# A change to a kernel

A Trainium2 kernel in raw Bass. Each change is traced through the code before it is run; then its result is given, and at the end why.

## The inputs

From the reference program:

~~~python
D_MODEL = 1024
BATCH = 1
SEQ = 256
DEPTH = 2
DEC_BATCH = 1
DEC_SEQ = 64
PAST_LEN = 128
CHUNK = 64
WINDOW = 128
HEAD_DIM = 64
SWA_HEADS = 8
SWA_KV_HEADS = 2
FOX_HEADS = 8
D_FF = 2816
CONV_W = 3
ROPE_THETA = 10000.0
Q_BLOCK = 128
LN_EPS = 1e-5
NEG = -1e30
ALPHA = (2.0 * DEPTH) ** 0.25
BETA = (8.0 * DEPTH) ** -0.25
SWA_Q = SWA_HEADS * HEAD_DIM
SWA_KV = SWA_KV_HEADS * HEAD_DIM
FOX_W = FOX_HEADS * HEAD_DIM
SIZES = [SWA_Q, SWA_KV, SWA_KV, FOX_W, FOX_W, FOX_W, FOX_HEADS, D_MODEL, D_MODEL]
SPLIT_AT = [int(v) for v in np.cumsum(SIZES)[:-1]]
D_IN = int(sum(SIZES))
V_COLS = [(SWA_Q + SWA_KV, SWA_Q + 2 * SWA_KV), (SWA_Q + 2 * SWA_KV + 2 * FOX_W, SWA_Q + 2 * SWA_KV + 3 * FOX_W)]
SCALE = HEAD_DIM ** -0.5
kernel_name = 'hybrid_swa_sink_fox_convffn_stream_step'
_drawn_inputs = setup_inputs
def setup_inputs(seed: int = 0) -> dict:
    key = jax.random.key(seed)
    ks = jax.random.split(key, 32)
    f32 = jnp.float32
    nrm = lambda k, shape, s: jax.random.normal(k, shape, f32) * s
    swa_rows = min(WINDOW, PAST_LEN)
    col_scale = jnp.ones((D_IN,), f32)
    for lo, hi in V_COLS:
        col_scale = col_scale.at[lo:hi].set(BETA)
    return {
        'x_prompt': nrm(ks[0], (BATCH, SEQ, D_MODEL), 1.0),
        'x_sample': nrm(ks[1], (DEC_BATCH, DEC_SEQ, D_MODEL), 1.0),
        'cache_swa_k': nrm(ks[2], (DEPTH, DEC_BATCH, swa_rows, SWA_KV_HEADS, HEAD_DIM), 1.0),
        'cache_swa_v': nrm(ks[3], (DEPTH, DEC_BATCH, swa_rows, SWA_KV_HEADS, HEAD_DIM), 1.0),
        'cache_fox_k': nrm(ks[4], (DEPTH, DEC_BATCH, PAST_LEN, FOX_HEADS, HEAD_DIM), 1.0),
        'cache_fox_v': nrm(ks[5], (DEPTH, DEC_BATCH, PAST_LEN, FOX_HEADS, HEAD_DIM), 1.0),
        'cache_fox_logf': jax.nn.log_sigmoid(1.0 + nrm(ks[6], (DEPTH, DEC_BATCH, PAST_LEN, FOX_HEADS), 1.0)),
        'state_conv': nrm(ks[7], (DEPTH, DEC_BATCH, CONV_W - 1, D_FF), 1.0),
        'w_in': nrm(ks[8], (DEPTH, D_MODEL, D_IN), D_MODEL ** -0.5) * col_scale,
        'b_f': 1.0 + nrm(ks[9], (DEPTH, FOX_HEADS), 0.1),
        'attn_sink': nrm(ks[10], (DEPTH, SWA_HEADS), 0.1),
        'w_pa': nrm(ks[11], (DEPTH, SWA_Q, D_MODEL), SWA_Q ** -0.5),
        'w_pb': nrm(ks[12], (DEPTH, FOX_W, D_MODEL), FOX_W ** -0.5),
        'w_o': nrm(ks[13], (DEPTH, D_MODEL, D_MODEL), D_MODEL ** -0.5) * BETA,
        'ln1_g': 1.0 + nrm(ks[14], (DEPTH, D_MODEL), 0.02),
        'ln1_b': nrm(ks[15], (DEPTH, D_MODEL), 0.02),
        'w_gate': nrm(ks[16], (DEPTH, D_MODEL, D_FF), D_MODEL ** -0.5),
        'w_up': nrm(ks[17], (DEPTH, D_MODEL, D_FF), D_MODEL ** -0.5) * BETA,
        'conv_w': nrm(ks[18], (DEPTH, CONV_W, D_FF), CONV_W ** -0.5),
        'conv_b': nrm(ks[19], (DEPTH, D_FF), 0.01),
        'w_down': nrm(ks[20], (DEPTH, D_FF, D_MODEL), D_FF ** -0.5) * BETA,
        'ln2_g': 1.0 + nrm(ks[21], (DEPTH, D_MODEL), 0.02),
        'ln2_b': nrm(ks[22], (DEPTH, D_MODEL), 0.02),
    }
def setup_inputs(seed=0):
    import zlib
    import numpy as np
    out = dict(_drawn_inputs(seed))
    spreads = {}
    factors = {'cache_fox_k': 4.098,
     'cache_fox_v': 2.743,
     'cache_fox_logf': 8.0,
     'state_conv': 3.173,
     'attn_sink': 64.0,
     'conv_b': 35.562}
    for name, (base, spread) in spreads.items():
        noise = np.random.default_rng([zlib.crc32(name.encode()), seed]).standard_normal(out[name].shape)
        drawn = base * np.exp(spread * noise) if base else spread * noise
        out[name] = __import__('jax').numpy.asarray(drawn.astype(out[name].dtype))
    for name, factor in factors.items():
        out[name] = (out[name] * factor).astype(out[name].dtype)
    return out
~~~

## The kernel

This version passes the check below. Parts that the changes do not touch are left out, as marked.

~~~python
from contextlib import ExitStack
import numpy as np
import concourse.bass as bass
from concourse import mybir
P = 128
F32, F32R, BF16 = mybir.dt.float32, mybir.dt.float32r, mybir.dt.bfloat16
ALU = mybir.AluOpType
ACT = mybir.ActivationFunctionType
AX = mybir.AxisListType
DM, TP, TS, DEPTH, PAST = 1024, 256, 64, 2, 128
HD, DFF, CONV = 64, 2816, 3
CHUNK = 64
ALPHA = (2.0 * DEPTH) ** 0.25
SCALE = HD ** -0.5
# ... lines 15 to 18 left out
KC = DM // P
FT = DFF // P
KEYS = TOK + PAST
KV = 10
NH = 8
PAIRS = 8
C_QA, C_KA, C_VA, C_QB, C_KB, C_VB, C_F, C_GA, C_GB = 0, 512, 640, 768, 1280, 1792, 2304, 2312, 3336
P_STATE, P_CW, P_CB = 0, 2 * FT, 5 * FT
P_LN1G = 6 * FT
P_LN1B, P_LN2G, P_LN2B = P_LN1G + KC, P_LN1G + 2 * KC, P_LN1G + 3 * KC
P_ALL = P_LN1G + 4 * KC
# ... lines 30 to 33 left out
CB_ID, CB_FOX, CB_SWA, CB_SMP, CB_SEL, CB_SELS = 0, 128, 512, 896, 1088, 1088 + NH * P
CB_ALL = CB_SELS + 4 * P
SLOTS = 4
def unit_list():
# ... lines 38 to 43 left out
    units += [("pab", o, KC) for o in range(KC)] + [("wo", o, KC) for o in range(KC)]
    for j in range(FT):
        units += [("gate", j, KC), ("up", j, KC)]
    for o in range(KC):
        units += [("down", o, 0), ("down", o, 1), ("down", o, 2)]
    assert len(units) % SLOTS == 0
    return units
UNITS = unit_list()
NU = len(UNITS)
AHEAD = 3
DOWN_CHUNKS = [(0, 8), (8, 15), (15, FT)]
AT = {u[:2] + ((u[2],) if u[0] == "down" else ()): n for n, u in enumerate(UNITS) if u}
GROUPED = {AT[("forget", 0)]: 3, AT[("gate", 0)]: 3}
def unit_dmas(u):
    return {"qa": 2, "pab": 3}.get(UNITS[u][0], 1)
def credit(u):
    n = 1
    while u + n < NU and UNITS[u + n] is None:
        n += 1
    return n
TILES = []
for _u in UNITS:
    if _u is None:
        continue
    if _u[0] == "pab":
# ... lines 69 to 77 left out
    kind, i = tile
    return AT[("pab", i)] if kind in ("pa", "pb") else AT[("down", i, 2)] if kind == "down" else AT[tile]
SCHEDULE = {}
def at_unit(u, *step):
    SCHEDULE.setdefault(u, []).append(step)
TOP = -1
# ... lines 84 to 116 left out
for _u in range(TOP, NU):
    for _s, _i in SCHEDULE.get(_u, []):
# ... lines 119 to 123 left out
FROM_SHIFTED = 3
FIRST = KC
while len(USES) % 4:
    USES.append(None)
USE = {u: n for n, u in enumerate(USES) if u}
# ... lines 129 to 135 stand in the diff
    f[:, CF_ID:CF_ID + P] = np.eye(P)
    for m in range(P):
        f[m + 32 if m % 64 < 32 else m - 32, CF_ROT + m] = -1.0 if m % 64 < 32 else 1.0
    f[:, CF_MEAN:CF_MEAN + P] = 1.0 / DM
    half = HD // 2
    inv = (1.0 / (np.float32(THETA) ** (np.arange(half, dtype=np.float32) / np.float32(half)))).astype(np.float32)
    pos = np.concatenate([np.arange(TP), PAST + np.arange(TS)]).astype(np.float32)
    ang = (pos[None, :] * inv[np.arange(P) % half][:, None]).astype(np.float32)
# ... lines 144 to 164 left out
def build(nc, A, O):
    (y_prompt, y_sample, p_swa_k, p_swa_v, p_fox_k, p_fox_v, p_logf, p_conv,
     s_swa_k, s_swa_v, s_fox_k, s_fox_v, s_logf, s_conv) = O
    with ExitStack() as ctx:
        def sb(name, shape, dt=F32):
            return ctx.enter_context(nc.sbuf_tensor(name, shape, dt))
        def sem(name):
            return ctx.enter_context(nc.semaphore(name))
        raw = sb("raw", [P, SLOTS, KC * P])
        w_hi = sb("w_hi", [P, SLOTS, KC, P], F32R)
        w_lo = sb("w_lo", [P, SLOTS, KC, P], F32R)
        xT = sb("xT", [P, KC, TOK])
        act_hi = sb("act_hi", [P, KC, TOK], F32R)
# ... lines 178 to 190 left out
        gates = sb("gates", [P, 2 * KC, TOK])
        kcache = sb("kcache", [P, 5 * P])
        vcache = sb("vcache", [P, 5 * P])
# ... lines 194 to 197 left out
        par = sb("par", [P, P_ALL])
# ... lines 199 to 221 left out
        rden = sb("rden", [P, PAIRS, 5])
# ... lines 223 to 226 left out
        tails = sb("tails", [P, 4 * FT])
        tails_t = sb("tails_t", [4 * FT, P])
        merged_a = probs_t[:].rearrange("p a b -> p (a b)")[:, 0:2 * TOK].rearrange("p (a b) -> p a b", a=2)
        vectors = probs[:].rearrange("p a b -> p (a b)").rearrange("p (k t) -> p k t", t=TOK)
        shift, sum_q, sum_sq, mean_q, mean_sq, spread = [vectors[:, k, :] for k in range(6)]
        rstd = roped_b
        eps_t, warm = sb("eps_t", [P, 1]), sb("warm", [P, 1])
        xin = gates[:].rearrange("p a b -> p (a b)")[:, 0:3 * DM].rearrange("p (t d) -> p t d", t=3)
        bank = [ctx.enter_context(nc.psum_tensor(f"bank{i}", [P, 512], F32)) for i in range(8)]
        id32, rot = cf[:, CF_ID:CF_ID + P], cf[:, CF_ROT:CF_ROT + P]
        mean_w = cf[:, CF_MEAN:CF_MEAN + P]
        cos, sin = cf[:, CF_COS:CF_COS + TOK], cf[:, CF_SIN:CF_SIN + TOK]
        id16 = cb[:, CB_ID:CB_ID + P]
        cb_wide = kv[:].rearrange("p a b -> p (a b)")[:, 0:CB_ALL]
        masks_in, masks_ready = sem("masks_in"), sem("masks_ready")
        tables_in = sem("tables_in")
# ... lines 243 to 249 stand in the diff
        a_gated, b_gated = sem("a_gated"), sem("b_gated")
        spare_done = sem("spare_done")
        cache_turned, logf_turned = sem("cache_turned"), sem("logf_turned")
        params_ready = sem("params_ready")
        x_copied = sem("x_copied")
        x_hi_made, x_split = sem("x_hi_made"), sem("x_split")
        z_ready, log_ready, logf_ready, f_ready = sem("z_ready"), sem("log_ready"), sem("logf_ready"), sem("f_ready")
        roped = sem("roped")
        kv_turned = sem("kv_turned")
        max_ready, exp_done, sink_done, probs_ready = (sem("max_ready"), sem("exp_done"), sem("sink_done"),
                                                       sem("probs_ready"))
        turned_act, turned_dve = sem("turned_act"), sem("turned_dve")
        o_hi_made, o_split = sem("o_hi_made"), sem("o_split")
        m_ready, m_hi_made, m_split = sem("m_ready"), sem("m_hi_made"), sem("m_split")
        r_ready, shift_ready, shifted, squared = sem("r_ready"), sem("shift_ready"), sem("shifted"), sem("squared")
        summed, mean_copied, var_ready = sem("summed"), sem("mean_copied"), sem("var_ready")
        mean_squared = sem("mean_squared")
        centred = sem("centred")
        spread_ready, scaled = sem("spread_ready"), sem("scaled")
        history_set, gate_copied, conv_begun, conv_done = (sem("history_set"), sem("gate_copied"), sem("conv_begun"),
# ... lines 270 to 276 stand in the diff
        set_once = sem("set_once")
        act_chain, dve_chain = sem("act_chain"), sem("dve_chain")
        gate_pass = sem("gate_pass")
        def n(l, k, per):
            return l * per + k
# ... lines 282 to 306 left out
        Y_BANKS = bank[4:7] + bank[0:3]
# ... lines 308 to 317 left out
        def _(sp):
            sp.dma_start(cf[:, 0:CF_COS], A["const_f"][:, 0:CF_COS]).then_inc(matrices_in, 16)
            for half in range(2):
                cols = slice(half * DM // 2, (half + 1) * DM // 2)
                sp.dma_start(xin[:, 0:2, cols],
                             A["x_prompt"][0].rearrange("(t p) d -> p t d", p=P)[:, :, cols]).then_inc(x_in[half], 16)
                sp.dma_start(xin[0:TS, 2, cols], A["x_sample"][0][:, cols]).then_inc(x_in[half], 16)
            def columns(w, l, c0, width=P):
                return w[l].rearrange("(c p) e -> p c e", p=P)[:, :, c0:c0 + width]
            def small_inputs(l):
                def load(dst, src):
                    sp.dma_start(dst, src).then_inc(inputs_in, 16)
                sp.wait_ge(o_split, n(l, 1, PAIRS))
                sp.sem_inc(gate_pass, 1)
                load(rows_a[0:2 * FT, :], A["state_conv"][l, 0].rearrange("r (j p) -> (r j) p", p=P))
                load(rows_a[2 * FT:5 * FT, :], A["conv_w"][l].rearrange("r (j p) -> (r j) p", p=P))
                load(rows_b[0:FT, :], A["conv_b"][l].rearrange("(j p) -> j p", p=P))
                for k, name in enumerate(("ln1_g", "ln1_b", "ln2_g", "ln2_b")):
                    load(rows_b[FT + k * KC:FT + (k + 1) * KC, :], A[name][l].rearrange("(j p) -> j p", p=P))
# ... lines 337 to 349 stand in the diff
                    slot = u % SLOTS
                    sp.wait_ge(lo_made, unit_n(l, u + 1))
                    sp.sem_inc(gate_pass, 1)
                    flat = raw[:, slot, :]
                    dst = flat.rearrange("p (c e) -> p c e", e=P)
                    if kind == "qa":
                        for g in range(2):
                            sp.dma_start(dst[:, :, g * HD:(g + 1) * HD],
                                         columns(A["w_in"], l, C_QA + (i + 4 * g) * HD, HD)).then_inc(landed[slot], 16)
                    elif kind == "pab":
                        wa = A["w_pa"][l].rearrange("(g t p) e -> g p t e", g=2, p=HD)
# ... lines 361 to 363 left out
                        sp.dma_start(dst[:, 4:8, :], columns(A["w_pb"], l, i * P)).then_inc(landed[slot], 16)
                    elif kind == "down":
                        k0, k1 = DOWN_CHUNKS[c]
                        sp.dma_start(dst[:, 0:k1 - k0, :],
                                     columns(A["w_down"], l, i * P)[:, k0:k1, :]).then_inc(landed[slot], 16)
                    else:
                        w, c0 = {"ka": ("w_in", C_KA), "va": ("w_in", C_VA), "kb": ("w_in", C_KB),
                                 "vb": ("w_in", C_VB), "qb": ("w_in", C_QB), "ga": ("w_in", C_GA), "forget": ("w_in", C_F),
                                 "gb": ("w_in", C_GB), "wo": ("w_o", 0), "gate": ("w_gate", 0),
                                 "up": ("w_up", 0)}[kind]
# ... lines 374 to 385 stand in the diff
                pool.wait_ge(wait_sem, value)
                pool.sem_inc(gate_pass, 1)
            pool.wait_ge(x_in[1], 32)
            pool.dma_start(cf[:, CF_COS:CF_ALL], A["const_f"][:, CF_COS:CF_ALL]).then_inc(tables_in, 16)
            pool.dma_start(cb_wide, A["const_b"]).then_inc(masks_in, 16)
            pool.wait_ge(masks_in, 16)
            nc.gpsimd.tensor_copy(cb[:], cb_wide).then_inc(masks_ready, 1)
            with pool.Fori(0, DEPTH) as l:
                keep = PAST - TS
                pool.dma_start(s_swa_k[l, 0, 0:keep], A["cache_swa_k"][l, 0, TS:PAST]).then_inc(stored, 16)
                pool.dma_start(s_swa_v[l, 0, 0:keep], A["cache_swa_v"][l, 0, TS:PAST]).then_inc(stored, 16)
                passed(logf_turned, n(l, 1, 1))
                pool.dma_start(p_logf[l, 0].rearrange("(t p) h -> p t h", p=P), logf_t[:, 0:2, :]).then_inc(logf_stored, 16)
                pool.dma_start(s_logf[l, 0], logf_t[0:TS, 2, :]).then_inc(logf_stored, 16)
                def store_kv(dst_p, dst_s, f0, nf, window_only):
                    cols = slice(f0 * P, (f0 + nf) * P)
                    if window_only:
                        pool.dma_start(dst_p[l, 0].rearrange("t h d -> t (h d)"), kv[:, 1, cols]).then_inc(kv_stored, 16)
                        pool.dma_start(dst_s[l, 0, keep:PAST].rearrange("t h d -> t (h d)"),
                                       kv[0:TS, 2, cols]).then_inc(kv_stored, 16)
                    else:
                        pool.dma_start(dst_p[l, 0].rearrange("(t p) h d -> p t (h d)", p=P),
                                       kv[:, 0:2, cols]).then_inc(kv_stored, 16)
                        pool.dma_start(dst_s[l, 0].rearrange("t h d -> t (h d)"),
                                       kv[0:TS, 2, cols]).then_inc(kv_stored, 16)
# ... lines 411 to 422 left out
            pool.wait_ge(kv_stored, 16 * STORES_KV * DEPTH)
            pool.wait_ge(logf_stored, 32 * DEPTH)
            pool.wait_ge(conv_stored, 32 * DEPTH)
            pool.wait_ge(stored, 32 * DEPTH)
        @block.tensor
        def _(pe):
# ... lines 429 to 443 left out
            def products(out, slot, n_chunks, hi, lo, k0, begin, end, ready=None, c0=0):
                for c in range(n_chunks):
# ... lines 446 to 450 left out
                    mm = pe.matmul(out, wl, hi[:, k0 + c, :], start=False, stop=end and c == n_chunks - 1)
                return mm
            def group(l, u0, count):
                pe.wait_ge(lo_made, unit_n(l, u0 + count) + SLOTS)
                split_n = KC if UNITS[u0][0] == "gate" else 0
                outs = [bank[TILE[UNITS[u][:2]] % 4][:, 0:TOK] for u in range(u0, u0 + count)]
                for c in range(KC):
                    pe.wait_ge(x_hi_made, n(l, split_n + c + 1, 2 * KC))
                    for k, out in enumerate(outs):
                        slot = (u0 + k) % SLOTS
                        pe.matmul(out, w_hi[:, slot, c, :], act_hi[:, c, :], start=c == 0, stop=False)
                        pe.matmul(out, w_lo[:, slot, c, :], act_hi[:, c, :], start=False, stop=False)
                    pe.wait_ge(x_split, n(l, split_n + c + 1, 2 * KC))
                    for k, out in enumerate(outs):
                        mm = pe.matmul(out, w_hi[:, (u0 + k) % SLOTS, c, :], act_lo[:, c, :], start=False,
                                       stop=c == KC - 1)
                        if c == KC - 1:
                            mm.then_inc(unit_used, 1)
            def unit(l, u):
# ... lines 470 to 476 stand in the diff
                    if fresh:
                        pe.wait_ge(fresh[0], fresh[1](k))
                if kind == "pab":
                    for part, k0 in (("pa", 0), ("pb", 4)):
                        out = claim_tile(l, (part, i))
                        mm = products(out[:, 0:TOK], slot, 4, o_hi, o_lo, k0, True, True, ready, c0=k0)
                elif kind == "down":
                    k0, k1 = DOWN_CHUNKS[c]
                    out = claim_tile(l, ("down", i)) if c == 0 else bank[TILE[("down", i)] % 4]
                    mm = products(out[:, 0:TOK], slot, k1 - k0, h_hi, h_lo, k0, c == 0, c == 2, ready)
                else:
                    out = claim_tile(l, (kind, i))
                    mm = products(out[:, 0:TOK], slot, KC, act_hi, act_lo, 0, True, True, ready)
                mm.then_inc(unit_used, credit(u))
            def done(mm):
                mm.then_inc(spare_done, 1)
            def turned(out, src):
                rows, cols = src.shape
                if cols == P:
                    return pe.transpose(out, src, id32[0:rows, 0:rows])
                return pe.matmul(out, src, id32[0:rows, 0:rows], start=True, stop=True)
            def settled():
                pe.sem_inc(gate_pass, 1)
            def step(l, kind, i):
# ... lines 501 to 504 left out
                elif kind == "cache" and i == 0:
                    pe.wait_ge(inputs_in, 16 * n(l, LANDED_INPUTS, LANDED_INPUTS))
                    b = claim(l, ("cache", 0))
                    for t in range(4):
                        mm = turned(b[:, t * P:(t + 1) * P], kcache[:, (t + 1) * P:(t + 2) * P])
# ... lines 510 to 520 left out
                elif kind == "logft":
# ... lines 522 to 524 left out
                    for t in range(3):
                        w = P if t < 2 else TS
                        mm = turned(b[0:w, t * NH:(t + 1) * NH], logf[:, t * P:t * P + w])
                    done(mm)
                elif kind == "kv":
# ... lines 530 to 536 left out
                    for t in range(3):
                        w = P if t < 2 else TS
                        mm = turned(b[0:w, t * P:(t + 1) * P], src[:, t * P:t * P + w])
# ... lines 540 to 542 left out
                elif kind == "turn":
                    pe.wait_ge(probs_ready, n(l, i + 1, PAIRS))
                    pr = probs[:, i % 2, :]
                    for hd in range(2):
                        b = claim(l, (f"t{hd}", i))
                        for k in range(3):
                            c0 = 3 * P * hd + k * P
                            mm = turned(b[:, k * P:(k + 1) * P], pr[:, c0:c0 + P])
# ... lines 551 to 574 left out
            def scores(l, p):
# ... lines 576 to 594 left out
                for hd, b in enumerate(outs):
# ... lines 596 to 599 left out
                    done(pe.matmul(b[:, 0:3 * P], id16, cb[:, mask:mask + 3 * P], start=False, stop=True))
                b = claim(l, ("s2", p))
                settled()
                for hd in range(2):
                    rows = slice(hd * HD, (hd + 1) * HD)
                    mm = pe.matmul(b[rows, 0:TS + PAST], qT[rows, p, TP:TOK], k[rows, TP:KEYS],
                                   start=True, stop=not fox)
                if fox:
                    pe.matmul(b[:, 0:TS + PAST], cb[0:72, CB_SELS + (p - 4) * P:CB_SELS + (p - 3) * P],
                              fparts[:, 3 * P:3 * P + TS + PAST], start=False, stop=False)
                    mm = pe.matmul(b[:, 0:TS + PAST], id16, cb[:, CB_SMP:CB_SMP + TS + PAST], start=False, stop=True)
# ... lines 611 to 616 stand in the diff
                b = claim(l, ("o", p))
                settled()
                f = 6 + p - 4 if fox else 1
                sample = P
                steps = [(lambda v, vc: kv[:, 0, v], lambda hd: probs_t[:, hd, 0:P], 0, P, True, True),
                         (lambda v, vc: kv[:, 0, v], lambda hd: probs_t[:, hd, P:2 * P], P, TP, False, False),
                         (lambda v, vc: kv[:, 1, v], lambda hd: probs_t[:, hd, 2 * P:3 * P], P, TP, False, True),
                         (lambda v, vc: vcache[:, vc], lambda hd: probs_t[:, 2, hd * TS:(hd + 1) * TS], TP, TOK, False,
                          False),
                         (lambda v, vc: kv[0:TS, 2, v],
                          lambda hd: probs_t[0:TS, 2, sample + hd * TS:sample + (hd + 1) * TS], TP, TOK, False, True)]
                for values_of, probs_of, c0, c1, start, stop in steps:
                    for hd in range(2):
# ... lines 630 to 632 left out
                        mm = pe.matmul(b[rows, c0:c1], values_of(v, vc), probs_of(hd), start=start, stop=stop,
                                       skip_group_check=True)
                done(mm)
            pe.wait_ge(matrices_in, 16)
            for o in range(KC):
                if o % (KC // 2) == 0:
                    pe.wait_ge(x_in[2 * o // KC], 32)
                if o >= 4:
                    pe.wait_ge(x_copied, o - 3)
                for t in range(3):
                    w = P if t < 2 else TS
# ... lines 644 to 666 stand in the diff
            chain = [0]
            def link(ins):
                chain[0] += 1
                ins.then_inc(act_chain, 1)
                act.wait_ge(act_chain, chain[0])
            def hi_part(l, u):
                kind, _, c = UNITS[u]
# ... lines 674 to 677 left out
                sc.copy(w_hi[:, slot, :, :].rearrange("p c e -> p (c e)")[:, 0:w],
                        raw[:, slot, 0:w]).then_inc(hi_made, credit(u))
# ... lines 680 to 682 left out
            def after(l, u):
                kind, i, c = UNITS[u]
                if kind == "forget":
                    b = tile_wait(l, ("forget", 0))
                    act.wait_ge(inputs_in, 16 * n(l, LANDED_INPUTS, LANDED_INPUTS))
                    sc.activation(fz[:], b[0:NH, 0:TOK], ACT.Identity, bias=b_f[:]).then_inc(copied, 1)
                elif kind in ("qa", "qb"):
                    b = tile_wait(l, (kind, i))
                    sc.activation(qT[:, i + (4 if kind == "qb" else 0), :], b[:, 0:TOK], ACT.Copy,
                                  scale=SCALE).then_inc(copied, 1)
                elif kind == "kb":
                    b = tile_wait(l, (kind, i))
                    sc.copy(kT[:, 1 + i, 0:TOK], b[:, 0:TOK]).then_inc(copied, 1)
                elif kind in ("ka", "va", "vb"):
                    b = tile_wait(l, (kind, i))
                    k = 0 if kind == "ka" else value_stage(1 if kind == "va" else 6 + i)
                    if kind == "vb":
                        back = ("kv", 6 + i - 2) if i >= 2 else ("kv", 1)
                        act.wait_ge(spare_done, spare(l, back)[1])
                        act.wait_ge(roped, n(l, 1, 5))
                    sc.copy(stage[:, k, :], b[:, 0:TOK]).then_inc(copied, 1)
                elif kind in ("ga", "gb"):
                    b = tile_wait(l, (kind, i))
                    sc.activation(gates[:, i + (KC if kind == "gb" else 0), :], b[:, 0:TOK], ACT.Tanh,
                                  scale=0.5).then_inc(copied, 1)
                elif kind == "gate":
                    b = tile_wait(l, ("gate", i))
# ... lines 710 to 713 left out
                    sc.copy(e[:, 4 + TP:4 + TOK], b[:, TP:TOK]).then_inc(copied, 1)
# ... lines 715 to 717 left out
                    sc.activation(conv[:, i % 2, :], e[:, 2:4 + TOK], ACT.Identity,
                                  bias=par[:, P_CB + i:P_CB + i + 1],
                                  scale=par[:, P_CW + 2 * FT + i:P_CW + 2 * FT + i + 1]).then_inc(conv_begun, 1)
# ... lines 721 to 744 left out
            def step(l, kind, i):
                if kind == "logf":
                    act.wait_ge(copied, n(l, COPIED[("forget", 0)], N_COPIED))
                    link(sc.activation(fe[:], fz[:], ACT.Abs))
                    link(sc.activation(fe[:], fe[:], ACT.Exp, scale=-1.0))
                    sc.activation(fe[:], fe[:], ACT.Ln, bias=1.0).then_inc(log_ready, 1)
                elif kind == "scores":
                    pr = probs[:, i % 2, :]
                    for g, (key, c0, w) in enumerate(GROUPS):
                        b, v = spare(l, (f"s{key}", i))
                        src = b[:, c0:c0 + w]
                        if g == 0:
                            act.wait_ge(max_ready, n(l, i + 1, PAIRS))
                            if i >= 2:
                                act.wait_ge(spare_done, spare(l, ("t2", i - 2))[1])
                        at = 3 * P * key + c0
                        ins = sc.activation(pr[:, at:at + w], src, ACT.Exp, bias=nmax[:, i, g:g + 1],
                                            accum_out=den[:, i, g:g + 1])
                        if g in (1, 3, 4):
                            ins.then_inc(exp_done, 1)
                    if i < 4:
                        sc.activation(sink_e[:, i, :], sink_e[:, i, :], ACT.Exp).then_inc(sink_done, 1)
                elif kind == "turn":
                    if i > 0:
                        act.wait_ge(spare_done, spare(l, ("o", i - 1))[1])
                    b, v = spare(l, ("t0", i))
                    act.wait_ge(spare_done, v)
                    sc.copy(probs_t[:, 0, :], b[:, 0:3 * P]).then_inc(turned_act, 1)
                    b, v = spare(l, ("t2", i))
                    act.wait_ge(spare_done, v)
                    sc.copy(probs_t[:, 2, 0:P], b[:, 0:P])
                    sc.copy(probs_t[0:TS, 2, P:2 * P], b[0:TS, P:2 * P]).then_inc(turned_act, 1)
                elif kind == "values":
                    b, v = spare(l, ("o", i))
                    act.wait_ge(spare_done, v)
                    sc.copy(o_hi[:, i, :], b[:, 0:TOK]).then_inc(o_hi_made, 1)
                elif kind == "shift":
                    b, v = spare(l, ("shift", i))
                    act.wait_ge(spare_done, v)
                    sc.activation(shift, b[:, 0:TOK], ACT.Copy, scale=float(KC)).then_inc(shift_ready, 1)
                elif kind == "root":
                    sc.activation(warm[:], eps_t[:], ACT.Sqrt)
                elif kind == "norm":
                    b, v = spare(l, ("mean", i))
                    act.wait_ge(spare_done, v)
                    sc.activation(mean_sq, b[:, 0:TOK], ACT.Square).then_inc(mean_squared, 1)
                    sc.copy(mean_q, b[:, 0:TOK]).then_inc(mean_copied, 1)
# ... lines 792 to 803 stand in the diff
                sc.copy(act_hi[:, o, :], xT[:, o, :]).then_inc(x_hi_made, 1)
            for u in range(AHEAD):
                hi_part(0, u)
            with act.Fori(0, DEPTH) as l:
                act.wait_ge(x_hi_made, KC * (2 * l + 1))
# ... lines 809 to 811 left out
                for kind, i in SCHEDULE[TOP]:
                    step(l, kind, i)
                for u in range(NU):
                    if u + AHEAD >= NU:
                        with act.If(l < DEPTH - 1):
                            hi_part(l + 1, u + AHEAD - NU)
                    elif UNITS[u + AHEAD]:
                        hi_part(l, u + AHEAD)
                    if AT[("pab", 0)] < u <= AT[("wo", 0)]:
                        merged_hi(l, u - 1 - AT[("pab", 0)])
                    if u in SQUARES_AT:
                        square(l, *SQUARES_AT[u])
                    if UNITS[u]:
# ... lines 825 to 830 stand in the diff
            chain = [0]
            def link(ins):
                chain[0] += 1
                ins.then_inc(dve_chain, 1)
                dve.wait_ge(dve_chain, chain[0])
# ... lines 836 to 845 left out
            def after(l, u):
                kind, i, c = UNITS[u]
                if kind == "pab":
# ... lines 849 to 853 left out
                    ve.scalar_tensor_tensor(ma, g, 1.0, b[:, 0:TOK], ALU.add, ALU.mult).then_inc(a_gated, 1)
                    b = tile_wait(l, ("pb", i))
                    gb = gates[:, KC + i, :]
                    ve.scalar_tensor_tensor(gb, gb, 1.0, b[:, 0:TOK], ALU.add, ALU.mult).then_inc(b_gated, 1)
                    dve.wait_ge(b_gated, n(l, i + 1, KC))
                    ve.tensor_tensor(ma, ma, gb, ALU.add).then_inc(m_ready, 1)
# ... lines 860 to 863 left out
                elif kind == "gate":
# ... lines 865 to 875 left out
                    ve.scalar_tensor_tensor(cv, e[:, 0:2 + TOK], par[:, P_CW + i:P_CW + i + 1], cv, ALU.mult,
                                            ALU.add).then_inc(conv_done, 1)
# ... lines 878 to 894 left out
            def norm_tile(l, kind, norm, o):
                for k in {3: (1,), 4: (2, 3)}.get(o, (o - 1,) if o > 4 else ()):
# ... lines 897 to 900 left out
                    ins = ve.tensor_tensor(sum_sq, gates[:, KC, :] if k == 1 else sum_sq, gates[:, KC + k, :], ALU.add)
# ... lines 902 to 930 left out
            def step(l, kind, i):
# ... lines 932 to 979 left out
                elif kind == "rope":
# ... lines 981 to 989 left out
                    ve.tensor_tensor(out, roped_a[:], roped_b[:], ALU.add).then_inc(roped, 1)
                elif kind == "kv":
                    b, v = spare(l, ("kv", i))
                    dve.wait_ge(spare_done, v)
# ... lines 994 to 996 left out
                    ve.tensor_copy(kv[0:TS, 2, i * P:(i + 1) * P], b[0:TS, 2 * P:3 * P]).then_inc(kv_turned, 1)
                elif kind == "scores":
                    for g, (key, c0, w) in enumerate(GROUPS):
                        b, v = spare(l, (f"s{key}", i))
                        if g in (0, 2, 4):
                            dve.wait_ge(spare_done, v)
                        ins = ve.tensor_reduce(nmax[:, i, g:g + 1], b[:, c0:c0 + w], AX.X, ALU.max, negate=True)
                    if i < 4:
# ... lines 1005 to 1007 left out
                        ins = ve.tensor_tensor(sink_e[:, i, :], sink5[:, i, :], nmax[:, i, :], ALU.add)
                    ins.then_inc(max_ready, 1)
                elif kind == "soften":
                    dve.wait_ge(exp_done, n(l, 3 * i + 3, 3 * PAIRS))
# ... lines 1012 to 1015 left out
                    for g, (key, c0, w) in enumerate(GROUPS):
                        pr = probs[:, i % 2, 3 * P * key + c0:3 * P * key + c0 + w]
                        ins = ve.tensor_scalar(pr, pr, rden[:, i, g:g + 1], None, ALU.mult)
                    ins.then_inc(probs_ready, 1)
                elif kind == "turn":
                    if i > 0:
                        dve.wait_ge(spare_done, spare(l, ("o", i - 1))[1])
                    b, v = spare(l, ("t1", i))
                    dve.wait_ge(spare_done, v)
                    ve.tensor_copy(probs_t[:, 1, :], b[:, 0:3 * P]).then_inc(turned_dve, 1)
                elif kind == "values":
                    b, v = spare(l, ("o", i))
                    dve.wait_ge(o_hi_made, n(l, i + 1, PAIRS))
                    ve.tensor_tensor(o_lo[:, i, :], b[:, 0:TOK], o_hi[:, i, :].bitcast(F32),
                                     ALU.subtract).then_inc(o_split, 1)
                elif kind == "norm":
                    dve.wait_ge(mean_squared, n(l, i + 1, 2))
                    b, v = spare(l, ("square", i))
                    dve.wait_ge(spare_done, v)
                    ve.tensor_tensor(spread, b[:, 0:TOK], mean_sq, ALU.subtract).then_inc(var_ready, 1)
                    def centre(o):
# ... lines 1037 to 1062 stand in the diff
                    dve.wait_ge(rows_free, n(l, 1, 1))
                    ve.tensor_copy(tails_t[:], b[0:4 * FT, 0:P]).then_inc(tails_turned, 1)
            dve.sem_inc(lo_made, SLOTS)
            dve.sem_inc(unit_used, SLOTS)
            dve.sem_inc(o_split, 1)
# ... lines 1068 to 1072 left out
            for o in range(KC):
                dve.wait_ge(spare_done, o + 1)
                ve.tensor_copy(xT[:, o, :], bank[4 + o % 4][:, 0:TOK]).then_inc(x_copied, 1)
            dve.wait_ge(x_copied, KC)
            dve.sem_inc(var_ready, 2)
            for o in range(KC):
                dve.wait_ge(x_hi_made, o + 1)
                ve.tensor_tensor(act_lo[:, o, :], xT[:, o, :], act_hi[:, o, :].bitcast(F32),
                                 ALU.subtract).then_inc(x_split, 1)
            for u in range(AHEAD):
                lo_part(0, u)
            with dve.Fori(0, DEPTH) as l:
                dve.wait_ge(x_split, KC * (2 * l + 1))
# ... lines 1086 to 1090 left out
                for u in range(NU):
# ... lines 1092 to 1095 left out
                    if u + AHEAD >= NU:
                        with dve.If(l < DEPTH - 1):
                            lo_part(l + 1, u + AHEAD - NU)
                    elif UNITS[u + AHEAD] and u not in NORM_UNITS:
                        lo_part(l, u + AHEAD)
                    if UNITS[u] and u != NORM_UNITS[1]:
                        after(l, u)
                    if u == NORM_UNITS[0]:
# ... lines 1104 to 1114 stand in the diff
        (DEPTH, 1, PAST, 2, HD), (DEPTH, 1, PAST, 2, HD), (DEPTH, 1, TS, NH, HD), (DEPTH, 1, TS, NH, HD),
        (DEPTH, 1, TS, NH), (DEPTH, 1, CONV - 1, DFF)]
def kernel(**inputs):
    import concourse.bacc as bacc
    from concourse.bass_utils import run_bass_kernel_spmd
    nc = bacc.Bacc("TRN2", target_bir_lowering=False, num_devices=1)
    const_f, const_b = constants()
    arrays, A, O = {}, {}, []
    for name, value in {**inputs, "const_f": const_f, "const_b": const_b}.items():
        a = np.ascontiguousarray(value)
        arrays["in_" + name] = a
        A[name] = nc.dram_tensor("in_" + name, a.shape, mybir.dt.from_np(a.dtype), kind="ExternalInput").ap()
    for k, shape in enumerate(OUTS):
        O.append(nc.dram_tensor(f"out_{k}", shape, F32, kind="ExternalOutput").ap())
# ... lines 1129 to 1131 left out
~~~

## The check

Each version is built for the chip and then run in the instruction-level simulator with its race detector on. The run must end, and the outputs must be finite and agree with the reference within bounds. A version can fail by a data race, a semaphore race, a deadlock, NaN or inf, wrong values, a read of memory that it has not written, or a refusal by the build. The simulator fills memory that was never written with NaN and refuses most reads of bytes that still belong to an earlier tile.

## Change 1, to the kernel above

~~~diff
--- before.py
+++ after.py
@@ -129,7 +129,7 @@
 USED = {u: n + 1 for n, u in enumerate(USE)}
 N_USES = len(USED)
 KV_TILES = [("ka", 0), ("va", 0)] + [("kb", t) for t in range(4)] + [("vb", t) for t in range(4)]
-LANDED_INPUTS = 14
+LANDED_INPUTS = 12
 STORES_KV = 8
 def constants():
     f = np.zeros((P, CF_ALL), np.float32)
@@ -243,7 +243,7 @@
         matrices_in = sem("matrices_in")
         x_in = [sem("x_in0"), sem("x_in1")]
         landed = [sem(f"landed{i}") for i in range(SLOTS)]
-        inputs_in = sem("inputs_in")
+        inputs_in, vcache_in = sem("inputs_in"), sem("vcache_in")
         hi_made, lo_made = sem("hi_made"), sem("lo_made")
         unit_used = sem("unit_used")
         copied = sem("copied")
@@ -270,7 +270,8 @@
                                                            sem("conv_done"))
         gelu_done, h_ready, h_hi_made, h_split = sem("gelu_done"), sem("h_ready"), sem("h_hi_made"), sem("h_split")
         tail_copied, tails_turned = sem("tail_copied"), sem("tails_turned")
-        y_copied, y_stored = sem("y_copied"), sem("y_stored")
+        y_ready, y_turned, y_copied = sem("y_ready"), sem("y_turned"), sem("y_copied")
+        y_copied_act, y_stored = sem("y_copied_act"), sem("y_stored")
         rows_free = sem("rows_free")
         kv_stored, logf_stored, conv_stored, stored = (sem("kv_stored"), sem("logf_stored"), sem("conv_stored"),
                                                        sem("stored"))
@@ -337,13 +338,17 @@
                 load(lf_cache[:], A["cache_fox_logf"][l, 0])
                 load(b_f[:], A["b_f"][l].rearrange("(h a) -> h a", a=1))
                 load(sinks[:], A["attn_sink"][l].rearrange("(a h) -> a h", a=1).to_broadcast([P, NH]))
-                for tile, s, f in ((kcache, "cache_swa_k", "cache_fox_k"), (vcache, "cache_swa_v", "cache_fox_v")):
-                    load(tile[:, 0:P], A[s][l, 0].rearrange("t h d -> t (h d)"))
-                    load(tile[:, P:5 * P], A[f][l, 0].rearrange("t h d -> t (h d)"))
+                load(kcache[:, 0:P], A["cache_swa_k"][l, 0].rearrange("t h d -> t (h d)"))
+                load(kcache[:, P:5 * P], A["cache_fox_k"][l, 0].rearrange("t h d -> t (h d)"))
+            def cached_values(l):
+                for cols, name in ((slice(0, P), "cache_swa_v"), (slice(P, 5 * P), "cache_fox_v")):
+                    sp.dma_start(vcache[:, cols], A[name][l, 0].rearrange("t h d -> t (h d)")).then_inc(vcache_in, 16)
             with sp.Fori(0, DEPTH) as l:
                 for u in range(NU):
                     if u == AHEAD:
                         small_inputs(l)
+                    if u == AHEAD + 2:
+                        cached_values(l)
                     if UNITS[u] is None:
                         continue
                     kind, i, c = UNITS[u]
@@ -374,12 +379,13 @@
                         sp.dma_start(dst, columns(A[w], l, c0 + i * P)).then_inc(landed[slot], 16)
             for half in range(2):
                 cols = slice(half * DM // 2, (half + 1) * DM // 2)
-                sp.wait_ge(y_copied, 3 * half + 2)
-                sp.dma_start(y_prompt[0].rearrange("(t p) d -> p t d", p=P)[:, :, cols],
-                             xin[:, 0:2, cols]).then_inc(y_stored, 16)
-                sp.wait_ge(y_copied, 3 * half + 3)
+                sp.wait_ge(y_copied, 2 * half + 1)
+                sp.dma_start(y_prompt[0, 0:P, cols], xin[:, 0, cols]).then_inc(y_stored, 16)
+                sp.wait_ge(y_copied_act, half + 1)
+                sp.dma_start(y_prompt[0, P:TP, cols], xin[:, 1, cols]).then_inc(y_stored, 16)
+                sp.wait_ge(y_copied, 2 * half + 2)
                 sp.dma_start(y_sample[0][:, cols], xin[0:TS, 2, cols]).then_inc(y_stored, 16)
-            sp.wait_ge(y_stored, 64)
+            sp.wait_ge(y_stored, 96)
         @block.gpsimd
         def _(pool):
             def passed(wait_sem, value):
@@ -470,7 +476,8 @@
                 kind, i, c = UNITS[u]
                 slot = u % SLOTS
                 pe.wait_ge(lo_made, unit_n(l, u + 1) + SLOTS)
-                fresh = {("pab", 0): (o_split, lambda k: n(l, k + 1, PAIRS) + 1),
+                fresh = {("forget", 0): (x_split, lambda k: n(l, k + 1, 2 * KC)),
+                         ("pab", 0): (o_split, lambda k: n(l, k + 1, PAIRS) + 1),
                          ("wo", 0): (m_split, lambda k: n(l, k + 1, KC)),
                          ("down", 0): (h_split, lambda k: n(l, k + 1, FT))}.get((kind, i))
                 def ready(k):
@@ -611,6 +618,7 @@
                 done(mm)
             def values(l, p):
                 fox = p >= 4
+                pe.wait_ge(vcache_in, 32 * n(l, 1, 1))
                 pe.wait_ge(kv_turned, n(l, (p - 4 + 7) if fox else 2, KV))
                 pe.wait_ge(turned_act, n(l, 2 * p + 2, 2 * PAIRS))
                 pe.wait_ge(turned_dve, n(l, p + 1, PAIRS))
@@ -644,23 +652,29 @@
                     mm = turned(bank[4 + o % 4][:, t * P:t * P + w], xin[0:w, t, o * P:(o + 1) * P])
                 done(mm)
             with pe.Fori(0, DEPTH) as l:
-                for kind, i in SCHEDULE[TOP]:
-                    step(l, kind, i)
+                with pe.If(l > 0):
+                    for kind, i in SCHEDULE[TOP]:
+                        step(l, kind, i)
+                    group(l, 0, AHEAD)
+                with pe.Else():
+                    for u in range(AHEAD):
+                        unit(l, u)
+                    for kind, i in SCHEDULE[TOP]:
+                        step(l, kind, i)
                 for u in range(NU):
-                    if u in GROUPED:
+                    if 0 < u and u in GROUPED:
                         group(l, u, GROUPED[u])
                     elif UNITS[u] and not any(u0 < u < u0 + GROUPED[u0] for u0 in GROUPED):
                         unit(l, u)
                     for kind, i in SCHEDULE.get(u, []):
                         step(l, kind, i)
-            for k in range(6):
-                half, t = k // 3, k % 3
-                w = P if t < 2 else TS
-                for c in range(4):
-                    o = 4 * half + c
-                    pe.wait_ge(x_split, DEPTH * 2 * KC + o + 1)
-                    mm = turned(Y_BANKS[k][0:w, c * P:(c + 1) * P], xT[:, o, t * P:t * P + w])
-                done(mm)
+            for o in range(KC):
+                pe.wait_ge(y_ready, o + 1)
+                for t in range(3):
+                    w, c = P if t < 2 else TS, o % (KC // 2)
+                    mm = turned(Y_BANKS[3 * (o // (KC // 2)) + t][0:w, c * P:(c + 1) * P], xT[:, o, t * P:t * P + w])
+                    if c == KC // 2 - 1:
+                        mm.then_inc(y_turned, 1)
         @block.scalar
         def _(act):
             sc = nc.scalar
@@ -792,12 +806,26 @@
                     act.wait_ge(var_ready, n(l, i + 1, 2) + 2)
                     sc.activation(spread, spread, ACT.Sqrt, bias=eps_t[:]).then_inc(spread_ready, 1)
                     g0, b0 = (P_LN1G, P_LN1B) if i == 0 else (P_LN2G, P_LN2B)
-                    for o in range(KC):
-                        act.wait_ge(scaled, n(l, KC * i + o + 1, 2 * KC))
-                        for out in (xT[:, o, :], act_hi[:, o, :])[o == 0:]:
-                            ins = sc.activation(out, gates[:, KC + o, :], ACT.Identity,
-                                                bias=par[:, b0 + o:b0 + o + 1], scale=par[:, g0 + o:g0 + o + 1])
-                        ins.then_inc(x_hi_made, 1)
+                    def affine(out, o):
+                        return sc.activation(out, gates[:, KC + o, :], ACT.Identity, bias=par[:, b0 + o:b0 + o + 1],
+                                             scale=par[:, g0 + o:g0 + o + 1])
+                    def split_tiles():
+                        for o in range(KC):
+                            act.wait_ge(scaled, n(l, KC * i + o + 1, 2 * KC))
+                            if o > 0:
+                                affine(xT[:, o, :], o)
+                            affine(act_hi[:, o, :], o).then_inc(x_hi_made, 1)
+                    def output_tiles():
+                        for o in range(KC):
+                            act.wait_ge(scaled, n(l, KC * i + o + 1, 2 * KC))
+                            affine(xT[:, o, :], o).then_inc(y_ready, 1)
+                    if i == 0:
+                        split_tiles()
+                    else:
+                        with act.If(l < DEPTH - 1):
+                            split_tiles()
+                        with act.Else():
+                            output_tiles()
             act.wait_ge(set_once, 4)
             for o in range(KC):
                 act.wait_ge(x_copied, o + 1)
@@ -825,6 +853,10 @@
                         after(l, u)
                     for kind, i in SCHEDULE.get(u, []):
                         step(l, kind, i)
+            for half in range(2):
+                act.wait_ge(y_turned, 3 * half + 2)
+                sc.copy(xin[:, 1, half * DM // 2:(half + 1) * DM // 2],
+                        Y_BANKS[3 * half + 1][:]).then_inc(y_copied_act, 1)
         @block.vector
         def _(dve):
             ve = nc.vector
@@ -1037,26 +1069,40 @@
                         ve.tensor_tensor(gates[:, o, :], gates[:, o, :], mean_q, ALU.subtract).then_inc(centred, 1)
                     dve.wait_ge(mean_copied, n(l, i + 1, 2))
                     centre(0)
+                    centre(1)
                     dve.wait_ge(spread_ready, n(l, i + 1, 2))
                     link(ve.reciprocal(rstd[:], spread))
                     g0, b0 = (P_LN1G, P_LN1B) if i == 0 else (P_LN2G, P_LN2B)
+                    def scale(o):
+                        dve.wait_ge(centred, n(l, KC * i + o + 1, 2 * KC))
+                        ve.tensor_tensor(gates[:, KC + o, :], gates[:, o, :], rstd[:], ALU.mult).then_inc(scaled, 1)
                     def lo(o):
                         dve.wait_ge(x_hi_made, KC + n(l, KC * i + o + 1, 2 * KC))
                         ve.tensor_tensor(act_lo[:, o, :], xT[:, o, :], act_hi[:, o, :].bitcast(F32),
                                          ALU.subtract).then_inc(x_split, 1)
-                    for o in range(KC):
-                        dve.wait_ge(centred, n(l, KC * i + o + 1, 2 * KC))
-                        ve.tensor_tensor(gates[:, KC + o, :], gates[:, o, :], rstd[:], ALU.mult).then_inc(scaled, 1)
-                        if o == 0:
-                            dve.wait_ge(scaled, n(l, KC * i + 1, 2 * KC))
-                            link(ve.tensor_scalar(xT[:, 0, :], gates[:, KC, :], par[:, g0:g0 + 1], par[:, b0:b0 + 1],
-                                                  ALU.mult, ALU.add))
-                            lo(0)
-                        if o + 1 < KC:
-                            centre(o + 1)
-                        if o > 1:
-                            lo(o - 1)
-                    lo(KC - 1)
+                    def split_tiles():
+                        scale(0)
+                        scale(1)
+                        dve.wait_ge(scaled, n(l, KC * i + 1, 2 * KC))
+                        link(ve.tensor_scalar(xT[:, 0, :], gates[:, KC, :], par[:, g0:g0 + 1], par[:, b0:b0 + 1],
+                                              ALU.mult, ALU.add))
+                        for o in range(KC):
+                            lo(o)
+                            if o + 2 < KC:
+                                centre(o + 2)
+                                scale(o + 2)
+                    def output_tiles():
+                        for o in range(KC):
+                            scale(o)
+                            if o + 2 < KC:
+                                centre(o + 2)
+                    if i == 0:
+                        split_tiles()
+                    else:
+                        with dve.If(l < DEPTH - 1):
+                            split_tiles()
+                        with dve.Else():
+                            output_tiles()
                 elif kind == "tails":
                     b, v = spare(l, ("tails", 0))
                     dve.wait_ge(spare_done, v)
@@ -1104,11 +1150,12 @@
                         lo_part(l, u + AHEAD)
                     for kind, i in SCHEDULE.get(u, []):
                         step(l, kind, i)
-            for k in range(6):
-                half, t = k // 3, k % 3
-                w = P if t < 2 else TS
-                dve.wait_ge(spare_done, FIRST + DEPTH * N_USES + k + 1)
-                ve.tensor_copy(xin[0:w, t, half * DM // 2:(half + 1) * DM // 2], Y_BANKS[k][0:w, :]).then_inc(y_copied, 1)
+            for half in range(2):
+                for t in (0, 2):
+                    w = P if t < 2 else TS
+                    dve.wait_ge(y_turned, 3 * half + t + 1)
+                    ve.tensor_copy(xin[0:w, t, half * DM // 2:(half + 1) * DM // 2],
+                                   Y_BANKS[3 * half + t][0:w, :]).then_inc(y_copied, 1)
 OUTS = [(1, TP, DM), (1, TS, DM),
         (DEPTH, 1, 128, 2, HD), (DEPTH, 1, 128, 2, HD), (DEPTH, 1, TP, NH, HD), (DEPTH, 1, TP, NH, HD),
         (DEPTH, 1, TP, NH), (DEPTH, 1, CONV - 1, DFF),
~~~

### Trace

Step 1. The hunks, in order.
- `LANDED_INPUTS` goes from 14 to 12.
- New semaphores: `vcache_in`, `y_ready`, `y_turned`, `y_copied_act`.
- SP: the two `vcache` loads move out of `small_inputs` into `cached_values(l)`, issued at u == 5, on `vcache_in`.
- SP tail: six output stores instead of four, final wait 96.
- PE `unit`: a `fresh` entry for `("forget", 0)` on `x_split`.
- PE `values`: a wait on `vcache_in`.
- PE layer loop: an `If`/`Else` ahead of the unit loop runs units 0 to 2 and the TOP steps; the unit loop's condition becomes `0 < u and u in GROUPED`.
- PE tail: output transposes go o by o, on `y_ready` and `y_turned`.
- ACT norm: `split_tiles` or `output_tiles`; ACT tail copies `xin` tile 1.
- DVE norm: reordered centre/scale/lo, with the same two forms; DVE tail copies tiles 0 and 2.

Step 2. Is 12 the true count? The printed loads are `state_conv`, `conv_w`, `conv_b`, four norm vectors, `lf_cache`, `b_f`, `sinks`: 10. The two `kcache` loads make 12. Every printed wait uses `16 * n(l, LANDED_INPUTS, LANDED_INPUTS)`, that is 192 and then 384. The counts agree.

Step 3. Can `vcache` be overwritten while layer 0's values still read it? SP at u == 3 of layer 1 waits `o_split` at n(1, 1, 8) = 9. The DVE preload is 1, so this needs all 8 pairs of layer 0, each of whose splits follows its value matmuls. `cached_values` comes after that on the same queue. PE waits 32 in layer 0 and 64 in layer 1, the full counts of two DMAs each. The second layer's DMAs are issued only after the first wait was passed, so no increments mix. This move is ordered.

Step 4. Which units run in PE's layer loop? First, where is `("forget", 0)`? Lines 38 to 43 are left out, but `group(l, 0, AHEAD)` takes the place of the group of 3 at `AT[("forget", 0)]`. The new `fresh` wait is on forget alone, while units 0 to 2 all read `act_hi` and `act_lo`. The guard `0 < u` only has meaning if key 0 is in `GROUPED`. So the printed lines point to forget being unit 0.

Step 5. The loop by hand for layer 0. The `Else` branch runs `unit(0, 0)`, `unit(0, 1)`, `unit(0, 2)` and then the TOP steps. Next comes `for u in range(NU)`.
- u = 0: `0 < u` is false, so the `elif` is tested. `UNITS[0]` is the forget tuple, hence true. `any(u0 < u < u0 + GROUPED[u0])` with u0 = 0 asks 0 < 0, false; with u0 = `AT[("gate", 0)]` it is false too. `not any(...)` is therefore true, and `unit(0, 0)` is called again.
- u = 1: 0 < 1 < 3 is true, so it is skipped.
- u = 2: skipped likewise.
Before the change, u = 0 was caught by `if u in GROUPED`, so the strict comparison never mattered. Now unit 0 is emitted twice in each layer. In layer 1 it follows `group(1, 0, 3)`.

Step 6. Does anything stop the second copy? `unit` waits on `lo_made` at `unit_n(l, 1) + SLOTS`, already met by the first call. The `fresh` waits on `x_split` are already met as well. `claim_tile` is left out; a wait there for the bank's previous tile was met the first time. Nothing printed in `unit` skips a repeated call.

Step 7. What does the second copy touch? It writes the forget tile's bank, `bank[TILE[("forget", 0)] % 4]`, again. ACT reads that bank in `after`: `sc.activation(fz[:], b[0:NH, 0:TOK], ...)`, released by the first forget product and by `inputs_in`. PE's second write is not made to wait for ACT's `copied` on this tile by any visible line. PE's TOP `cache` step also waits `inputs_in`, so both are released around the same DMA completion. An ACT read and a PE write of one bank and quadrant with no order between them is the PSUM collision that the Trainium skill's PSUM page describes.

Step 8. The weights. The second copy reads `w_hi` and `w_lo` slot 0 (0 % 4). ACT at u = 1 issues `hi_part(l, 4)`, which writes `w_hi[:, 0]`, and DVE's `lo_part` writes `w_lo[:, 0]`. Their guard is `unit_used`, which already counted unit 0 after its first run. So the overwrite is free to proceed while the second copy reads: another unordered pair.

Step 9. The count. `mm.then_inc(unit_used, credit(u))` runs twice for unit 0, so `unit_used` stands at least one too high from there and two too high after layer 1's repeat. Consumers wait for totals in which each unit counts once. A consumer of a later unit can pass when the unit before it ends. ACT or DVE can then read a bank still being accumulated, and a slot can be refilled while PE reads it. No wait becomes harder to meet, so this surplus leads to races and perhaps stale values, and not to a hang.

Step 10. Remaining places: the norm. `centre(0)` and `centre(1)` precede `scale(0)` and `scale(1)`; for o = 0, `lo(0)`, `centre(2)`, `scale(2)`; for o = 5, `centre(7)`, `scale(7)`; for o = 6 and 7 only `lo`. All 8 tiles are centred and scaled once. `scale(o)` waits `centred` at o + 1, so the dependent read is guarded. ACT needs `scaled` at o + 1 before it raises `x_hi_made`, and DVE issues `scale(1)` before `lo(0)`, so there is no cycle.

Step 11. The last layer: `x_hi_made` and `x_split` are not raised in norm 2. The old tail's `x_split` wait is gone, replaced by `y_ready`, which reaches 8. PE raises `y_turned` at o = 3 three times and at o = 7 three times. DVE waits 1, 3, 4, 6 and ACT 2, 5, which match tiles 0, 2 and 1. The stores total 6 × 16 = 96.

Step 12. `xin` lies over `gates` columns 0 to 3071, tiles 0 to 9. ACT copies only after its eight affine reads, each behind `scaled`. DVE's half 0 copy into columns 2048 to 2559 follows its own reads of tiles 6 and 7 in queue order. The tiles 8 and 9 that ACT reads at o = 0 and 1 are finished by `y_turned` at 3. This alias raises no fault.

Step 13. Weighing. The repeated unit 0 is emitted on every schedule. Its accesses to the forget bank and to weight slot 0 have no ordering against ACT and DVE, and the surplus in `unit_used` loosens every later handshake. A race report is expected first, in layer 0. Wrong values are the weaker alternative, since the second copy would recompute the same numbers if it ran undisturbed. The forecast is a data race.

Verdict before the run: it fails with a data race (chance of passing: 6 in 100).

### Result

The version failed with a data race.

~~~text
RaceCondition: Single-core race (core 0)
READ(w_hi) without proper synchronization with prior op WRITE(w_hi) which is Activation instruction #14, but this READ is only synchronized with Activation instructions through #11.
Prior Instruction I-5696 : ACT TensorCopy wait:S[unit_used]>=R[Activation_tmp_5679] out=[dt.float32r@w_hi_set:[[4096, 128], [1, 1024]]] in=[dt.float32@raw_set:[[4096, 128], [1, 1024]]]  update:S[hi_made]++1
Current Instruction I-1546 :  PE Matmult wait:S[x_split]>=R[PE_tmp_1543] out=[dt.float32@bank0_set:[[512, 128], [1, 320]]] in=[dt.float32r@act_hi_set:[[2560, 128], [1, 320]], dt.float32r@w_hi_set:[[4096, 128], [1, 128]]] start_tensor_calc=True stop_tensor_calc=False tile_size=(128, 128) tile_position=(0, 0) 
~~~

## Trying a fix

Steps 5 and 8 found it: the PE `Matmult` I-1546 into `bank0`, waiting on `x_split`, is the repeated unit 0. It reads `w_hi` against Activation #14, likely `hi_part(0, 4)` refilling slot 0, while PE is synchronized only through #11. Units below `AHEAD` must run once.

~~~diff
--- before.py
+++ after.py
@@ -665,5 +665,5 @@
                     if 0 < u and u in GROUPED:
                         group(l, u, GROUPED[u])
-                    elif UNITS[u] and not any(u0 < u < u0 + GROUPED[u0] for u0 in GROUPED):
+                    elif u >= AHEAD and UNITS[u] and not any(u0 < u < u0 + GROUPED[u0] for u0 in GROUPED):
                         unit(l, u)
                     for kind, i in SCHEDULE.get(u, []):
~~~

Units 0 to 2 now come only from the `If`/`Else`, so slot 0 is read before its refill and `unit_used` counts each unit once. Any steps scheduled at u = 0 to 2 would still run. The remaining risk is a fault that the early race hid, in the reordered norm, the two-form last layer or the output tail. Their printed counts and the `xin` overlap agree, though left-out lines keep some doubt. Chance of passing: 85 in 100.

The patched version failed with a data race.

~~~text
RaceCondition: Single-core race (core 0)
WRITE(gates) without proper synchronization with prior op READ(gates) which is DVE instruction #1226, but this WRITE is only synchronized with DVE instructions through #1225.
Prior Instruction I-9027 : DVE TensorTensor wait:S[centred]>=R[DVE_tmp_8204] out=[dt.float32@gates_set+4480:[[5120, 128], [1, 320]]] in=[dt.float32@gates_set+1920:[[5120, 128], [1, 320]], dt.float32@roped_b_set:[[320, 128], [1, 320]]] op=AluOpType.mult  update:S[scaled]++1
Current Instruction I-9036 : DVE TensorCopy wait:S[y_turned]>=3 out=[dt.float32@gates_set+2048:[[5120, 64], [1, 512]]] in=[dt.float32@bank6_set:[[512, 64], [1, 512]]]  update:S[y_copied]++1
~~~

### A second try, on top of the first

The first fault is gone: the run now reaches the output tail, where a fault that it hid shows. The prior DVE #1226, I-9027, writes `gates` at 4480, tile 14, and reads 1920, tile 6: it is `scale(6)`. The current I-9036 is the tail copy for t = 2, half 0, into 2048 to 2559, inside tiles 6 and 7. Its `y_turned` of 3 needs only `y_ready` 4, hence `scaled` four into norm 2. `scale(7)` waits for the last `centred`, likely #1225, and nothing printed awaits `scale(6)`. Step 12's queue order does not suffice. The old tail followed `x_split` from every tile; the new tail drops that. DVE must await all DEPTH * 2 * KC = 32 `scaled` increments. ACT needs no such wait: its `affine(7)` already awaits 32.

~~~diff
--- before.py
+++ after.py
@@ -1151,4 +1151,5 @@
                     for kind, i in SCHEDULE.get(u, []):
                         step(l, kind, i)
+            dve.wait_ge(scaled, DEPTH * 2 * KC)
             for half in range(2):
                 for t in (0, 2):
~~~

The wait covers the reads by `scale(6)` and `scale(7)` before any DVE write to `xin`. It cannot deadlock, because all 32 scales precede it on the same queue and ACT already waits for that total. The half 1 copies into tiles 8 and 9 stay behind `y_turned` 6, which follows all of ACT's reads. A later fault in the stores or the output values remains possible, but their printed counts agree. Chance of passing: 90 in 100.

The patched version passed the check.

The run confirms both patches together; the patched version was not run on a chip. The wait cures the tail's fault. It also holds the first copy, t = 0 of half 0, which needs only tiles 0 and 1; a wait before t = 2 would do. Nothing else of the change is given up. "nothing printed awaits `scale(6)`" is false: ACT does, in `output_tiles`. "followed `x_split` from every tile" is false for half 0, which asked for tiles 0 to 3.

## Why change 1 failed

Each unit's products and its `unit_used` credit run once per layer, because that credit frees a weight slot. The rule comes from the code and the first message. Before the change `if u in GROUPED` caught unit 0, so the fallback's strict comparison never met it.

A chip is open to the first fault too. By the first message, nothing orders the refill with the read, and the extra `unit_used` increments release later slots early. The PSUM page makes an overlapping ACT read and PE write of one bank and quadrant a hardware error.

The second rule comes from the second message: a DVE write over bytes that an earlier DVE instruction reads needs a wait that covers that read's completion, or an explicit drain between the two; queue order alone does not satisfy the check. Before the change the cover was `lo(KC - 1)`. It waited for `x_hi_made` of the last tile, which ACT raised only after all of norm 2's `scaled` increments. `output_tiles` has no `lo`, so in the last layer that cover went with it.

The trace in hindsight. Step 5 decided the first fault, and step 8 found the reported pair. Step 4 inferred forget's place although the unit list's opening is left out; the first message and the patched version's pass support it. Step 6 guessed at the left-out `claim_tile`, so the bank race of step 7 stays open; the message names `w_hi`. The slot guard of step 8 is left out too, but the message shows the refill waiting on `unit_used`, though not how its register value is reckoned. Step 12 was wrong: it took DVE's queue order as enough for the half 0 copy over tiles 6 and 7, and the first try's forecast repeated it by saying that the `xin` overlap agrees. The patched version's pass also supports, in the simulator, the counts 12, 32 and 96 and the norm order of steps 2, 3, 10 and 11.

To carry over. When a loop's first trips are moved ahead of it, run the old loop at index 0 and check that both the new guard and its fallback branch skip them; a repeated unit reads a slot its first run has already released. When a branch drops a step, list the waits inside that step and see which later write relied on them.
